# A change to a kernel

A Trainium2 kernel in raw Bass for eight cores. Each change is traced through the code before it is run; then its result is given, and at the end why.

## The inputs

From the reference program:

~~~python
D_MODEL = 2048
BATCH = 8
SEQ = 2048
DEPTH = 1
D_MIX = D_MODEL
A_HEADS = 8
A_HEAD_DIM = D_MIX // 2 // A_HEADS
A_WIDTH = A_HEADS * A_HEAD_DIM
CHUNK = 128
B_WIDTH = D_MIX - A_WIDTH
CONV_W = 3
IN_COLS = 2 * A_WIDTH + 3 * B_WIDTH
N_GROUPS = 4
EXPERTS_PER_GROUP = 8
N_EXPERTS = N_GROUPS * EXPERTS_PER_GROUP
TOP_K = 2
D_EXPERT = D_MODEL // 4
MOE_BLOCK = 128
N_MOD = 6
EPS = 1e-6
def setup_inputs(seed: int = 0) -> dict:
    key = jax.random.key(seed)
    ks = jax.random.split(key, 24)
    f32 = jnp.float32
    nrm = lambda k, shape, sc: jax.random.normal(k, shape, f32) * sc
    L = DEPTH
    return {
        "x": jax.random.normal(ks[0], (BATCH, SEQ, D_MODEL), f32),
        "c": jax.random.normal(ks[1], (BATCH, D_MODEL), f32),
        "w_ada": nrm(ks[2], (L, D_MODEL, N_MOD * D_MODEL), 0.5 * D_MODEL ** -0.5),
        "b_ada": nrm(ks[3], (L, N_MOD * D_MODEL), 0.02),
        "norm1_g": 1.0 + nrm(ks[4], (L, D_MODEL), 0.02),
        "w_in": nrm(ks[5], (L, D_MODEL, IN_COLS), D_MODEL ** -0.5),
        "w_out": nrm(ks[6], (L, D_MIX, D_MODEL), D_MIX ** -0.5),
        "gmlp_w_s": nrm(ks[7], (L, A_HEADS, CHUNK, CHUNK), CHUNK ** -0.5),
        "gmlp_b_s": 1.0 + nrm(ks[8], (L, A_HEADS, CHUNK), 0.02),
        "gmlp_v_gain": 1.0 + nrm(ks[9], (L, A_HEADS, A_HEAD_DIM), 0.02),
        "conv_w": nrm(ks[10], (L, CONV_W, B_WIDTH), CONV_W ** -0.5),
        "conv_b": nrm(ks[11], (L, B_WIDTH), 0.02),
        "norm2_g": 1.0 + nrm(ks[12], (L, D_MODEL), 0.02),
        "w_router_group": nrm(ks[13], (L, D_MODEL, N_GROUPS), D_MODEL ** -0.5),
        "b_router_group": nrm(ks[14], (L, N_GROUPS), 0.01),
        "w_router_expert": nrm(ks[15], (L, D_MODEL, N_EXPERTS), D_MODEL ** -0.5),
        "b_router_expert": nrm(ks[16], (L, N_EXPERTS), 0.01),
        "w_gate_up": nrm(ks[17], (L, N_EXPERTS, D_MODEL, 2 * D_EXPERT), D_MODEL ** -0.5),
        "w_down": nrm(ks[18], (L, N_EXPERTS, D_EXPERT, D_MODEL), D_EXPERT ** -0.5),
        "w_ada_final": nrm(ks[19], (D_MODEL, 2 * D_MODEL), 0.5 * D_MODEL ** -0.5),
        "b_ada_final": nrm(ks[20], (2 * D_MODEL,), 0.02),
        "norm_f_g": 1.0 + nrm(ks[21], (D_MODEL,), 0.02),
    }
~~~

## The kernel

This version passes the check below. Parts that the changes do not touch are left out, as marked.

~~~python
import contextlib
import numpy as np
import concourse.bass as bass
import concourse.mybir as mybir
from concourse.bass_utils import run_bass_kernel_spmd
F32 = mybir.dt.float32
BF16 = mybir.dt.bfloat16
I32 = mybir.dt.int32
AF = mybir.ActivationFunctionType
ALU = mybir.AluOpType
AX = mybir.AxisListType
EPS = 1e-6
BIG = 30000.0
D, S, AW, BW = 2048, 2048, 1024, 1024
NG, EPG, DE, TN = 4, 8, 512, 512
H = AW // 128
NE = NG * EPG
NR = NG + NE
KD = D // 128
NT = S // 128
TPQ = TN // 128
NQ = S // TN
BWC = BW // 128
KE = DE // 128
UT = 256
NU = NE + (2 * S - NE) // UT
NPC = 6
PIECE = KD * 256
NRING = 4
LEAD = 2
NHG = 4
# ... lines 32 to 37 stand in the diff
class Count:
    def __init__(self):
        self.n = 0
    def now(self):
        return self.n
# ... lines 43 to 45 left out
class Plan:
    def __init__(self):
        self.number, self.bank, self.emptied, self.before = {}, {}, {}, {}
# ... lines 49 to 51 left out
    def group(self, key, by):
        g = len(self.number)
        self.number[key] = g + 1
        self.bank[key] = g % 6
        self.before[key] = self.of_bank[g % 6]
        self.n[by] += 1
        self.emptied[key] = (by, self.n[by])
        self.of_bank[g % 6] = key
    def rows(self, place):
# ... lines 61 to 68 stand in the diff
                self.rows(("v", qd, t))
            for h in (2 * qd, 2 * qd + 1):
                for tq in range(NQ):
                    self.group(("u", h, tq), "act")
# ... lines 73 to 93 left out
def row_halves(place):
    part, i, t = place
    if part == "v":
        return {5: (5 * i,), 10: (5 * i + 1,), 15: (5 * i + 2,)}.get(t, ())
    if part == "u":
        return (5 * (i // 2) + 3 + i % 2,) if t == 1 else ()
    return (20 + 7 * (i // 2) + 4 * (i % 2) + t,) if t < 3 or i % 2 == 0 else ()
def build():
    nc = bass.Bass("TRN2", target_bir_lowering=False)
    def din(name, shape, dt=F32):
# ... lines 104 to 110 stand in the diff
    n2g_d = din("norm2_g", [8, 256])
    w_in_d = din("w_in", [40, 128, KD * 128])
    w_out_d = din("w_out", [4, 128, KD * 512])
    wsT_d = din("wsT", [128, H * 128])
    bs_d = din("b_s", [H * 128])
    vg_d = din("v_gain", [128, H])
    cw_d = din("conv_w_pk", [128, 3 * BWC])
    cbias_d = din("conv_b_pk", [128, BWC])
    wr_d = din("wr", [128, KD * NR])
    rb_d = din("rb", [NR])
    wgu_d = din("w_gate_up", [NE, 128, 4, PIECE])
    wdn_d = din("w_down", [NE, 128, 2, PIECE])
    w_adaf_d = din("w_ada_final", [16, 128, KD * 256])
    b_adaf_d = din("b_ada_final", [16, 256])
    nfg_d = din("norm_f_g", [8, 256])
    ident_d = din("ident", [128, 128])
    triu_d = din("triu", [128, 128])
    triu0_d = din("triu0", [128, 128])
    ecst_d = din("ecst", [128, NE])
    rec_d = din("rec", [128, NT * 2 * 4], I32)
    unit_d = din("unit", [128, 2, NU])
    wrow_d = din("wrow", [128, NU * NPC])
    pid_d = din("pid", [128, 2])
# ... lines 134 to 139 left out
    plan = Plan()
    es = contextlib.ExitStack()
    with es:
        def sb(name, shape, dt=F32, stack=es):
            return stack.enter_context(nc.sbuf_tensor(name, list(shape), dt))
        def sem(name):
            return es.enter_context(nc.semaphore(name))
        pe, act, dve, pool, sp = nc.tensor, nc.scalar, nc.vector, nc.gpsimd, nc.sync
        identb = sb("identb", [128, 128], BF16)
        recs = sb("recs", [128, NT, 2, 4], I32)
# ... lines 150 to 153 left out
        rstd = sb("rstd", [128, 3, NT])
        big = sb("big", [128, 32768], BF16)
        thru = sb("thru", [128, 24576], BF16)
        bigf, thruf = big[:].bitcast(F32), thru[:].bitcast(F32)
        stage = [bigf[:, i * PIECE:(i + 1) * PIECE] for i in range(4)] + [thruf[:, i * PIECE:(i + 1) * PIECE] for i in range(2)]
        psT = es.enter_context(nc.psum_tensor("psT", [128, KD * 128], BF16))
        ps = [es.enter_context(nc.psum_tensor(f"ps{i}", [128, 512], F32)) for i in range(6)]
# ... lines 161 to 170 stand in the diff
        row_in, gain_in, row_ready, row_out = (sem(n) for n in ("row_in", "gain_in", "row_ready", "row_out"))
        wout_full, vec_in = [sem(f"wout_full{j}") for j in range(4)], [sem(f"vec_in{j}") for j in range(3)]
        x1_done, h2_ready = sem("x1_done"), sem("h2_ready")
        x1_out, h2_out = [sem(f"x1_out{j}") for j in range(3)], [sem(f"h2_out{j}") for j in range(2)]
        g_shift, g_exp, e_diff, e_exp = sem("g_shift"), sem("g_exp"), sem("e_diff"), sem("e_exp")
        chosen, place_ready, scattered = sem("chosen"), sem("place_ready"), sem("scattered")
        w_pre, w_in_place = sem("w_pre"), [sem(f"w_in_place{j}") for j in range(NPC)]
        gate2_in, hg_clear = sem("gate2_in"), sem("hg_clear")
        tk_full, hg_full = [sem(f"tk_full{j}") for j in range(4)], [sem(f"hg_full{j}") for j in range(NHG)]
        cast_a, cast_d = sem("cast_a"), sem("cast_d")
        htr_done, hgT_a, hgT_b, gu_done = sem("htr_done"), sem("hgT_a"), sem("hgT_b"), sem("gu_done")
        silu_done, act_done, dn_done, y_done = sem("silu_done"), sem("act_done"), sem("dn_done"), sem("y_done")
        y_out = [sem(f"y_out{j}") for j in range(NY)]
        mod_in, yy_full, x1_full = sem("mod_in"), [sem(f"yy_full{j}") for j in range(NEND)], [sem(f"x1_full{j}") for j in range(NEND)]
        pair_done, summed, f_squared, f_meaned, f_rooted, f_ready = (
            sem(n) for n in ("pair_done", "summed", "f_squared", "f_meaned", "f_rooted", "f_ready"))
        out_done = [sem(f"out_done{j}") for j in range(NEND)]
        chained = Count()
        def step(ins):
            return ins._wait_ge(chain, chained.now()).then_inc(chain, chained.up())
# ... lines 191 to 195 left out
        with contextlib.ExitStack() as s2:
            triub = sb("triub", [128, 128], BF16, s2)
            onesb = sb("onesb", [128, 128], BF16, s2)
            ecst = sb("ecst_t", [128, NE], F32, s2)
            unit = sb("unit_t", [128, 2, NU], F32, s2)
            wrow = sb("wrow_t", [128, NU, NPC], F32, s2)
            pid = sb("pid_t", [128, 2], F32, s2)
            cw = sb("cw", [128, 3, BWC], F32, s2)
            cbias = sb("cbias", [128, BWC], F32, s2)
            vgain = sb("vgain", [128, H], F32, s2)
            wrb = sb("wrb", [128, KD, NR], BF16, s2)
            rbb = sb("rbb", [128, NR], F32, s2)
            cact = sb("cact", [128, KD], F32, s2)
            cactb = sb("cactb", [128, KD], BF16, s2)
            bcol = sb("bcol", [128, 2 * KD], F32, s2)
            ncol = sb("ncol", [128, KD], F32, s2)
            mod1 = sb("mod1", [128, 2 * KD], F32, s2)
# ... lines 213 to 223 left out
            h1T = turn[:].rearrange("p (k t) -> p k t", t=S)
            yT = big[:].rearrange("p (k t) -> p k t", t=S)
            late = bigf[:, 8192:]
            wmT = late[:, 0:1024].rearrange("p (h t) -> p h t", t=128)
            bsb = late[:, 1024:2048].rearrange("p (h t) -> p h t", t=128)
            vt = [late[:, 2048 + 256 * j:2304 + 256 * j] for j in range(2)]
            vsq = late[:, 2560:2816]
            vsum, vrt = late[:, 2816:2848], late[:, 2848:2880]
            mk0 = late[:, 2880:3008]
# ... lines 233 to 242 stand in the diff
            cv = [tmp[:, 2056 + 512 * j:2568 + 512 * j] for j in range(2)]
            otmp = tmp[:, 0:1024]
            h2b = [tmp[:, 1024 * (j + 1):1024 * (j + 2)].bitcast(BF16) for j in range(2)]
            wout = [thru[:, 8192 * og:8192 * (og + 1)].rearrange("p (k n) -> p k n", n=512) for og in range(3)]
# ... lines 247 to 253 left out
            mi = spare[:, 3400:3400 + NE].bitcast(I32)
            mu = spare[:, 3440:3440 + NE]
            cum = [spare[:, 3480 + 64 * j:3480 + 64 * j + 2 * NE] for j in range(2)]
            widf = spare[:, 3072:3072 + NPC * NU].rearrange("p (u c) -> p u c", c=NPC)
# ... lines 258 to 269 stand in the diff
            def piece_columns(i):
                if i < 16:
                    qd, j = divmod(i, 4)
                    return 8 + 2 * qd + j if j < 2 else 2 * qd + j - 2
                jj, j = divmod(i - 16, 3)
                return (24, 32, 16)[j] + jj
            def piece_group(i):
                if i < 16:
                    qd, j = divmod(i, 4)
                    return plan.number[("v", qd, NT - 1) if j < 2 else ("u", 2 * qd + j - 2, NQ - 1)]
                jj, j = divmod(i - 16, 3)
# ... lines 281 to 303 stand in the diff
                def pieces(upto):
                    while nxt.now() < min(upto, 40):
                        pool_piece(nxt.now())
                        nxt.up()
                for qd in range(4):
# ... lines 309 to 321 left out
                for og in range(4):
                    if og == 0:
                        pool.wait_ge(mm_done, plan.number["row", NROW - 1])
                    elif og == 1:
                        pool.wait_ge(mm_done, max(piece_group(36), plan.number["z", H - 1, NQ - 1]))
                    else:
                        pool.wait_ge(mm_done, in_done)
                    pool.dma_start(out=wout[og].rearrange("p k n -> p (k n)"), in_=w_out_d[og]).then_inc(wout_full[og], 16)
                pool.wait_ge(list_empty, 16)
                for ti in range(NT):
                    pool.wait_ge(place_ready, 2 * (ti // TPQ + 1))
                    for kk in range(2):
                        pool.indirect_dma_start(out=list_d, out_offset=bass.IndirectOffsetOnAxis(ap=place[:, ti, kk:kk + 1], axis=0),
                                                in_=recs[:, ti, kk, :], in_offset=None).then_inc(scattered, 16)
                pool.wait_ge(scattered, 32 * 16)
            def sp_row(n):
                if n > 0:
                    sp.wait_ge(row_ready, n)
                sp.dma_start(out=rbias[0:1, :], in_=row_source(n)[1]).then_inc(row_in, 16)
                if row_gain(n) is not None:
# ... lines 342 to 362 stand in the diff
                    sp_row(n)
                sp.wait_ge(row_out, 16 * NROW)
                sp.wait_ge(mm_done, in_done)
                for j, (vec, v) in enumerate(((gate1b, 0), (sh2b, 1), (gv2b, 2))):
                    sp.dma_start(out=vec, in_=modv_d[v].partition_broadcast(128)).then_inc(vec_in[j], 16)
                    sp.dma_start(out=xq[j], in_=x_d[j * 128:(j + 1) * 128, :]).then_inc(x_full[j], 16)
                for t in range(NT):
                    rows = slice(t * 128, (t + 1) * 128)
                    sp.wait_ge(x1_done, t + 1)
                    sp.dma_start(out=x1_d[rows, :], in_=xq[t % 3]).then_inc(x1_out[t % 3], 16)
                    sp.wait_ge(h2_ready, t + 1)
                    sp.dma_start(out=h2_d[rows, :], in_=h2b[t % 2]).then_inc(h2_out[t % 2], 16)
                    if t + 3 < NT:
                        sp.wait_ge(x1_out[t % 3], 16 * (t // 3 + 1))
                        sp.dma_start(out=xq[t % 3], in_=x_d[(t + 3) * 128:(t + 4) * 128, :]).then_inc(x_full[t % 3], 16)
                sp.wait_ge(mm_done, plan.number["o", NT - 1, 3])
                for i in range(NPC):
                    sp.dma_start(out=stage[i], in_=wgu_d[0, :, i, :] if i < 4 else wdn_d[0, :, i - 4, :]).then_inc(w_pre, 16)
                for j in range(3):
# ... lines 382 to 389 stand in the diff
                act.activation(out=rstd[:, st, t:t + 1], in_=rstd[:, st, t:t + 1], func=AF.Sqrt).then_inc(rooted, 1)
            def act_turned(st, t):
# ... lines 392 to 422 stand in the diff
                            act.activation(out=yT[:, h, tq * TN:(tq + 1) * TN], in_=ps[plan.bank["u", h, tq]][:], func=AF.Gelu_apprx_tanh).then_inc(emptied["act"], 1)
                            if h % 2 == 0 and tq == 1:
                                act.wait_ge(v_meaned, qd + 1)
                                act.activation(out=vrt, in_=vrt, func=AF.Sqrt).then_inc(v_rooted, 1)
                for jj in range(BWC):
                    for tq in range(NQ):
                        n = NQ * jj + tq
                        act.wait_ge(mm_done, plan.number["c", jj, tq])
                        if jj == 0 and tq == 0:
                            act.wait_ge(list_empty, 16)
                        if n >= 2:
                            act.wait_ge(emptied["dve"], plan.emptied["x", (n - 2) // NQ, (n - 2) % NQ][1])
                        act.activation(out=cT[n % 2], in_=ps[plan.bank["c", jj, tq]][:], func=AF.Copy).then_inc(emptied["act"], 1)
# ... lines 436 to 450 left out
            def dve_norm(st, t):
                dve.wait_ge(squared, NT * st + t + 1)
                dve.tensor_scalar(out=rstd[:, st, t:t + 1], in0=ssum[:, st, t:t + 1], scalar1=1.0 / D, scalar2=EPS, op0=ALU.mult,
                                  op1=ALU.add).then_inc(meaned, 1)
                dve.wait_ge(rooted, NT * st + t + 1)
                dve.reciprocal(out=rstd[:, st, t:t + 1], in_=rstd[:, st, t:t + 1]).then_inc(chain, chained.up())
            def dve_turned(st, t):
                dve.wait_ge(tr_done, NT * st + t + 1)
                out = h1T[:, hk:, t * 128:(t + 1) * 128] if st == 0 else h2T[:, hk:, :]
                dve.tensor_copy(out=out, in_=psT[:, hk * 128:].rearrange("p (k t) -> p k t", t=128)).then_inc(turned_d, 1)
            gains = Count()
            def dve_row(n):
                key = ("row", n)
                dve.wait_ge(mm_done, plan.number[key])
                dve.wait_ge(row_in, 16 * (n + 1))
                if n > 0:
                    dve.wait_ge(row_out, 16 * n)
                dve.tensor_tensor(out=rowv[0:1, :], in0=ps[plan.bank[key]][0:1, :256], in1=rbias[0:1, :], op=ALU.add).then_inc(emptied["dve"], 1)
                dve.wait_ge(emptied["dve"], plan.emptied[key][1])
                if row_gain(n) is not None:
                    gains.up()
                    dve.wait_ge(gain_in, 16 * gains.now())
                    step(dve.scalar_tensor_tensor(out=rowv[0:1, :], in0=rowv[0:1, :], scalar=1.0, in1=rgain[0:1, :], op0=ALU.add, op1=ALU.mult))
                    dve.wait_ge(chain, chained.now())
                dve.engine_nop().then_inc(row_ready, 1)
            def dve_v(qd, t):
                key = ("v", qd, t)
                dve.wait_ge(emptied["act"], plan.emptied[key][1])
                step(dve.tensor_tensor(out=vsq, in0=vt[t % 2], in1=vt[t % 2], op=ALU.mult))
                if t == 0 and qd > 0:
                    dve.wait_ge(mm_done, plan.number["z", 2 * qd - 1, NQ - 1])
                dve.tensor_copy(out=vn[:, t, :], in_=vt[t % 2]).then_inc(v_used, 1)
                step(dve.tensor_reduce(out=vsum[:, 2 * t:2 * t + 2], in_=vsq.rearrange("p (h d) -> p h d", d=128), axis=AX.X, op=ALU.add))
# ... lines 484 to 490 left out
            def dve_z(h, tq):
                key = ("z", h, tq)
                cs = slice(tq * TN, (tq + 1) * TN)
# ... lines 494 to 500 left out
            def dve_conv(jj, tq):
                n = NQ * jj + tq
                j = n % 2
                cs = slice(tq * TN, (tq + 1) * TN)
# ... lines 505 to 521 left out
            def dve_out(t, og):
                key = ("o", t, og)
                cs = slice(og * 512, (og + 1) * 512)
# ... lines 525 to 532 left out
            def dve_h2(t):
# ... lines 534 to 540 left out
                for c in range(2):
                    cs = slice(c * 1024, (c + 1) * 1024)
# ... lines 543 to 592 left out
            def dve_units():
# ... lines 594 to 624 left out
                step(dve.tensor_tensor(out=rowf, in0=base[:, 1:].unsqueeze(2).to_broadcast([128, NU, 2]),
                                       in1=pid[:].unsqueeze(1).to_broadcast([128, NU, 2]), op=ALU.add))
                step(dve.tensor_copy(out=rowidx[:], in_=rowf))
                step(dve.tensor_tensor(out=far[:, 1:], in0=cur[:, 1:], in1=cur[:, :NU], op=ALU.is_equal))
                for c0, c1, n in ((0, 4, 4), (4, 6, 2)):
                    step(dve.tensor_scalar(out=base[:, 1:], in0=cur[:, 1:], scalar1=float(128 * n), scalar2=None, op0=ALU.mult))
# ... lines 631 to 671 stand in the diff
                        dve_row(n)
                    dve.wait_ge(v_rooted, qd + 1)
                    step(dve.reciprocal(out=vrt, in_=vrt))
                    dve_fold(2 * qd)
                    dve_fold(2 * qd + 1)
# ... lines 677 to 683 left out
                for jj in range(BWC):
                    for tq in range(NQ):
                        dve_conv(jj, tq)
                        for n in row_halves(("b", jj, tq)):
                            dve_row(n)
                for t in range(NT + 2):
# ... lines 690 to 696 stand in the diff
                        key = ("logit", t - 2)
                        dve.wait_ge(mm_done, plan.number[key])
                        dve.tensor_tensor(out=lg[:, (t - 2) % TPQ, :], in0=ps[plan.bank[key]][:, :NR], in1=rbb[:], op=ALU.add
                                          )._wait_ge(chain, chained.now()).then_inc(emptied["dve"], 1)
# ... lines 701 to 707 left out
                    if 1 <= t <= NT:
                        if t >= 2:
                            dve.wait_ge(mm_done, plan.number["logit", t - 2])
# ... lines 711 to 715 left out
            def bank(key):
                if plan.before[key] is not None:
                    by, count = plan.emptied[plan.before[key]]
                    pe.wait_ge(emptied[by], count)
                return ps[plan.bank[key]]
            def pe_group(key, n, pairs):
                b = bank(key)
                for k, (lhsT, rhs) in enumerate(pairs):
                    m = pe.matmul(b[:, :n], lhsT=lhsT, rhs=rhs, start=(k == 0), stop=(k == len(pairs) - 1))
                m.then_inc(mm_done, 1)
            def pe_piece(i):
# ... lines 727 to 733 stand in the diff
                m.then_inc(mm_done, 1)
            def pe_turn(st, t):
                pe.wait_ge(normed if st == 0 else h2_ready, t + 1)
                n = NT * st + t
                if n >= 1:
                    pe.wait_ge(turned_a, n)
                    pe.wait_ge(turned_d, n)
                src = xn[t % 2] if st == 0 else h2b[t % 2]
                for k in range(KD):
                    m = pe.transpose(out=psT[:, k * 128:(k + 1) * 128], in_=src[:, k * 128:(k + 1) * 128], identity=identb[:])
                m.then_inc(tr_done, 1)
# ... lines 745 to 747 left out
            def pe_rank(j):
                pe.wait_ge(chosen, j + 1)
                b = bank(("rank", j))
                for tt in range(TPQ):
                    ti = TPQ * j + tt
# ... lines 753 to 782 stand in the diff
                            pe_group(("u", h, tq), 512, [(ring[:, s, k, :], h1T[:, k, tq * TN:(tq + 1) * TN]) for k in range(KD)])
                            for n in row_halves(("u", h, tq)):
                                pe_row(n)
                        pe.wait_ge(v_folded, h + 1)
                        for tq in range(NQ):
# ... lines 788 to 791 left out
                            m.then_inc(mm_done, 1)
# ... lines 793 to 799 left out
                pe.wait_ge(y_ready, NQ * H)
                pe.wait_ge(emptied["dve"], plan.emptied["b", BWC - 1, NQ - 1][1])
# ... lines 802 to 825 left out
        with contextlib.ExitStack() as s4:
            ring = [sb(f"ring{j}", [128, PIECE], BF16, s4) for j in range(NRING - 1)] + [thru[:, 5 * PIECE:6 * PIECE]]
# ... lines 828 to 945 left out
            def dve_moe():
# ... lines 947 to 954 left out
                for g in range(NG_):
# ... lines 956 to 968 left out
                    if i >= 4:
                        for b in range(2):
                            n = 2 * u + b
                            for o in range(2):
                                d = 8 * u + 4 * (i - 4) + 2 * b + o
                                cs = slice((2 * (i - 4) + o) * 512, (2 * (i - 4) + o + 1) * 512)
# ... lines 975 to 979 left out
            def pe_turn(n):
                pe.wait_ge(hg_full[n % NHG], 16 * (n // NHG + 1))
                if n >= 1:
                    pe.wait_ge(hgT_a, n)
                    pe.wait_ge(hgT_b, n)
                for k in range(KD):
                    m = pe.transpose(out=psT[:, k * 128:(k + 1) * 128], in_=hg[n % NHG][:, k * 128:(k + 1) * 128], identity=identb[:])
                m.then_inc(htr_done, 1)
# ... lines 988 to 1031 left out
        with contextlib.ExitStack() as s5:
# ... lines 1033 to 1061 left out
            def dve_sum(ti):
                j = ti % NEND
                dve.wait_ge(x1_full[j], 16 * (ti // NEND + 1))
                for o in range(4):
                    n = 4 * ti + o
                    cs = slice(o * 512, (o + 1) * 512)
# ... lines 1068 to 1102 left out
def _tile_w(w, cw):
    K_, N_ = w.shape
    return np.ascontiguousarray(w.reshape(K_ // 128, 128, N_ // cw, cw).transpose(2, 1, 0, 3), dtype=np.float32)
def host_shared(w_ada, b_ada, norm1_g, w_in, w_out, gmlp_w_s, gmlp_b_s, gmlp_v_gain, conv_w, conv_b, norm2_g,
                w_router_group, b_router_group, w_router_expert, b_router_expert, w_gate_up, w_down, w_ada_final,
                b_ada_final, norm_f_g, **_):
    def f(a):
        return np.ascontiguousarray(a, dtype=np.float32)
# ... lines 1111 to 1117 stand in the diff
        "b_s": f(gmlp_b_s[0].reshape(-1)), "v_gain": f(gmlp_v_gain[0].T),
        "conv_w_pk": f(conv_w[0].reshape(3, BWC, 128).transpose(2, 0, 1).reshape(128, -1)),
        "conv_b_pk": f(conv_b[0].reshape(BWC, 128).T),
        "norm2_g": f(norm2_g[0].reshape(8, 256)),
        "wr": f(np.concatenate([w_router_group[0], w_router_expert[0]], axis=1).reshape(KD, 128, NR).transpose(1, 0, 2).reshape(128, -1)),
# ... lines 1123 to 1130 left out
        "ecst": np.tile((np.arange(NE) * S).astype(np.float32)[None, :], (128, 1)),
        "rec": np.ascontiguousarray(np.stack([np.stack([tok, 2 * tok + kk, 0 * tok, 0 * tok], axis=-1) for kk in range(2)], axis=2
                                             ).reshape(128, -1).astype(np.int32)),
        "unit": np.ascontiguousarray(np.tile(np.stack([np.arange(NU) + 1, np.arange(NU) * NU])[None], (128, 1, 1)).astype(np.float32)),
        "wrow": np.ascontiguousarray(np.tile(np.concatenate([4 * p + np.arange(4)[None, :], 2 * p + np.arange(2)[None, :]], axis=1)[:, None, :],
# ... lines 1136 to 1154 left out
~~~

## The check

Each version is built for the chip and then run in the instruction-level simulator with its race detector on. The run must end, and the outputs must be finite and agree with the reference within bounds. A version can fail by a data race, a semaphore race, a deadlock, NaN or inf, wrong values, a read of memory that it has not written, or a refusal by the build. The simulator fills memory that was never written with NaN and refuses most reads of bytes that still belong to an earlier tile. The race detector takes semaphore waits and drains, with what follows from them, as order. Queue order serves between TensorE's matmuls and transposes, except in the row-tile case below; on another engine it does not order a compute instruction's write after an earlier compute instruction's read, whatever the distance. It also counts as data races, when nothing orders them, two engines on one PSUM bank and 32-partition quadrant, reads included; two matmuls from different row tiles of one tiling mode into one bank and quadrant; and two Pool instructions in which different Q7 cores both read or both write the same 16 partitions, the cores being counted from each operand's start partition. A wait on an engine's compute instruction covers its earlier compute instructions. Most reads of SBUF or PSUM bytes last written under another tensor's name are refused, padding included.

## Change 1, to the kernel above

~~~diff
--- before.py
+++ after.py
@@ -32,6 +32,7 @@
 NY = 4
 FAR = 1.0e6
 NCOL = 16
+NCP = 32
 NCONST = 14
 NEND = 4
 NONE = 2 * S
@@ -61,8 +62,6 @@
         for n in row_halves(place):
             self.group(("row", n), "dve")
     def order(self):
-        for i in range(NCOL):
-            self.group(("col", i), "dve")
         for qd in range(4):
             for t in range(NT):
                 self.group(("v", qd, t), "act")
@@ -104,7 +103,8 @@
         return nc.dram_tensor(name, list(shape), dt, kind="ExternalInput").ap()
     x_d = din("x", [S, D])
     c_d = din("c_pk", [128, KD])
-    w_ada_d = din("w_ada", [48, 128, KD * 256])
+    w_col_d = din("w_col", [NCP, 128, KD * 128])
+    w_ada_d = din("w_ada", [32, 128, KD * 256])
     bcol_d = din("b_col", [128, 2 * KD])
     ncol_d = din("n_col", [128, KD])
     b_ada_d = din("b_ada", [48, 256])
@@ -161,10 +161,11 @@
         phase_end = sem("phase_end")
         c_in, sp_const, pool_const, setup, list_empty = (sem(n) for n in ("c_in", "sp_const", "pool_const", "setup", "list_empty"))
         c_act, cols_ready, mm_done, tr_done = (sem(n) for n in ("c_act", "cols_ready", "mm_done", "tr_done"))
+        col_full, col_cast_a, col_cast_d, col_used = [sem(f"col_full{j}") for j in range(4)], sem("col_cast_a"), sem("col_cast_d"), sem("col_used")
         emptied = {"act": sem("act_emptied"), "dve": sem("dve_emptied")}
-        half_full, w_full = [sem(f"half_full{j}") for j in range(6)], [sem(f"w_full{j}") for j in range(6)]
+        half_full, w_full = [sem(f"half_full{j}") for j in range(2)], [sem(f"w_full{j}") for j in range(6)]
         chain = sem("dve_chain")
-        x_full = [sem(f"x_full{j}") for j in range(3)]
+        x_full, xa_full = [sem(f"x_full{j}") for j in range(3)], [sem(f"xa_full{j}") for j in range(4)]
         squared, meaned, rooted, normed = (sem(n) for n in ("squared", "meaned", "rooted", "normed"))
         turned_a, turned_d, modded_a, modded_d = (sem(n) for n in ("turned_a", "turned_d", "modded_a", "modded_d"))
         v_used, v_meaned, v_rooted, v_folded, y_ready = (sem(n) for n in ("v_used", "v_meaned", "v_rooted", "v_folded", "y_ready"))
@@ -233,10 +234,12 @@
             ztmp = [late[:, 3072 + 512 * j:3584 + 512 * j] for j in range(2)]
             wv = [late[:, 4096 + 1024 * j:5120 + 1024 * j].bitcast(BF16).rearrange("p (t q) -> p t q", q=128) for j in range(2)]
             xn = [late[:, 6144 + 1024 * j:7168 + 1024 * j].bitcast(BF16) for j in range(2)]
-            xa = [bigf[:, D * j:D * (j + 1)] for j in range(3)]
-            half = [thru[:, 4096 * j:4096 * (j + 1)].rearrange("p (k n) -> p k n", n=256) for j in range(6)]
+            xa = [bigf[:, D * j:D * (j + 1)] for j in range(4)]
+            half = [thru[:, 4096 * j:4096 * (j + 1)].rearrange("p (k n) -> p k n", n=256) for j in range(2)]
             vn = thru[:, 8192:12288].rearrange("p (t d) -> p t d", d=256)
             ring = thru[:, 12288:24576].rearrange("p (j k n) -> p j k n", j=6, n=128)
+            raw = [thruf[:, 2048 * j:2048 * (j + 1)] for j in range(3)] + [late[:, 4096:6144]]
+            colb = [ring[:, j, :, :] for j in (0, 1, 4, 5)]
             none, identf = tmp[:, 0:2048].bitcast(I32), tmp[:, 2048:2176]
             cT = [tmp[:, 512 * j:512 * (j + 1)] for j in range(2)]
             pre = [tmp[:, 1024 + 516 * j:1538 + 516 * j] for j in range(2)]
@@ -258,12 +261,12 @@
             recf = recs[:].rearrange("p t k f -> p (t k f)").bitcast(F32).rearrange("p (t k f) -> p t k f", k=2, f=4)
             gv1p, sh1p = mod1[:, KD:], mod1[:, :KD]
             hk = KD // 2
-            KA = 11
+            KA = 13
             VEC = ("gate1", "sh2", "gv2", "gate2", "shf", "gvf")
             in_done = plan.number["b", BWC - 1, NQ - 1]
             NROW = 48
             def row_source(n):
-                return (w_ada_d[NCOL + n], b_ada_d[NCOL + n:NCOL + n + 1, :]) if n < 32 else (w_adaf_d[n - 32], b_adaf_d[n - 32:n - 31, :])
+                return (w_ada_d[n], b_ada_d[NCOL + n:NCOL + n + 1, :]) if n < 32 else (w_adaf_d[n - 32], b_adaf_d[n - 32:n - 31, :])
             def row_gain(n):
                 v = VEC[n // 8]
                 return {"gv2": n2g_d, "gvf": nfg_d}[v][n % 8:n % 8 + 1, :] if v in ("gv2", "gvf") else None
@@ -281,23 +284,23 @@
                 return plan.number["cxb"[j], jj, NQ - 1]
             def pool_piece(i):
                 slot = (i + 2) % 6
-                if i < 6:
-                    pool.wait_ge(mm_done, plan.number["col", {0: 15, 1: 10, 2: 11}[slot // 2]])
-                else:
+                if 2 <= i < 6:
+                    pool.wait_ge(col_used, NCP - 4 + (4, 5, 0, 1).index(slot) % 2 + (3 if i < 4 else 1))
+                elif i >= 6:
                     pool.wait_ge(mm_done, piece_group(i - 6))
                 pool.dma_start(out=ring[:, slot, :, :].rearrange("p k n -> p (k n)"), in_=w_in_d[piece_columns(i)]).then_inc(w_full[slot], 16)
             def pool_half(n):
-                pool.wait_ge(mm_done, plan.number[("col", 12 + n) if n < 2 else ("row", n - 2)])
+                if n < 2:
+                    pool.wait_ge((col_cast_d, col_cast_a)[n], NCP // 2)
+                else:
+                    pool.wait_ge(mm_done, plan.number["row", n - 2])
                 pool.dma_start(out=half[n % 2].rearrange("p k n -> p (k n)"), in_=row_source(n)[0]).then_inc(half_full[n % 2], 16)
             def pool_mix():
-                for i in range(NCOL):
-                    if i >= 6:
-                        pool.wait_ge(mm_done, plan.number["col", i - 6])
-                    pool.dma_start(out=half[i % 6].rearrange("p k n -> p (k n)"), in_=w_ada_d[i]).then_inc(half_full[i % 6], 16)
-                    if i == 5:
-                        pool.dma_start(out=triub[:], in_=triu_d).then_inc(pool_const, 16)
-                        pool.dma_start(out=wrb[:].rearrange("p k n -> p (k n)"), in_=wr_d).then_inc(pool_const, 16)
-                for i in range(6):
+                for i in range(2):
+                    pool_piece(i)
+                pool.dma_start(out=triub[:], in_=triu_d).then_inc(pool_const, 16)
+                pool.dma_start(out=wrb[:].rearrange("p k n -> p (k n)"), in_=wr_d).then_inc(pool_const, 16)
+                for i in (4, 5, 2, 3):
                     pool_piece(i)
                 nxt = Count()
                 nxt.n = 6
@@ -342,21 +345,32 @@
                     sp.dma_start(out=rgain[0:1, :], in_=row_gain(n)).then_inc(gain_in, 16)
                 sp.wait_ge(row_ready, n + 1)
                 sp.dma_start(out=modv_d[n // 8:n // 8 + 1, n % 8 * 256:(n % 8 + 1) * 256], in_=rowv[0:1, :]).then_inc(row_out, 16)
+            def sp_x(t):
+                sp.wait_ge(normed, t - 3)
+                sp.dma_start(out=xa[t % 4], in_=x_d[t * 128:(t + 1) * 128, :]).then_inc(xa_full[t % 4], 16)
+            def sp_consts():
+                for out, in_ in ((ecst[:], ecst_d), (pid[:], pid_d), (recs[:].rearrange("p t k f -> p (t k f)"), rec_d), (unit[:], unit_d),
+                                 (wrow[:].rearrange("p u c -> p (u c)"), wrow_d), (wmT.rearrange("p h t -> p (h t)"), wsT_d), (mk0, triu0_d),
+                                 (bsb.rearrange("p h t -> p (h t)"), bs_d.partition_broadcast(128)), (vgain[:], vg_d),
+                                 (cw[:].rearrange("p a b -> p (a b)"), cw_d), (cbias[:], cbias_d), (rbb[:], rb_d.partition_broadcast(128))):
+                    sp.dma_start(out=out, in_=in_).then_inc(sp_const, 16)
             def sp_mix():
                 for out, in_ in ((cact[:], c_d), (identf, ident_d)):
                     sp.dma_start(out=out, in_=in_).then_inc(c_in, 16)
                 for out, in_ in ((bcol[:], bcol_d), (ncol[:], ncol_d)):
                     sp.dma_start(out=out, in_=in_).then_inc(sp_const, 16)
-                for t in range(3):
-                    sp.dma_start(out=xa[t], in_=x_d[t * 128:(t + 1) * 128, :]).then_inc(x_full[t], 16)
-                for out, in_ in ((ecst[:], ecst_d), (pid[:], pid_d), (recs[:].rearrange("p t k f -> p (t k f)"), rec_d), (unit[:], unit_d),
-                                 (wrow[:].rearrange("p u c -> p (u c)"), wrow_d), (wmT.rearrange("p h t -> p (h t)"), wsT_d), (mk0, triu0_d),
-                                 (bsb.rearrange("p h t -> p (h t)"), bs_d.partition_broadcast(128)), (vgain[:], vg_d),
-                                 (cw[:].rearrange("p a b -> p (a b)"), cw_d), (cbias[:], cbias_d), (rbb[:], rb_d.partition_broadcast(128))):
-                    sp.dma_start(out=out, in_=in_).then_inc(sp_const, 16)
-                for t in range(3, NT):
-                    sp.wait_ge(normed, t - 2)
-                    sp.dma_start(out=xa[t % 3], in_=x_d[t * 128:(t + 1) * 128, :]).then_inc(x_full[t % 3], 16)
+                for t in range(4):
+                    sp.dma_start(out=xa[t], in_=x_d[t * 128:(t + 1) * 128, :]).then_inc(xa_full[t], 16)
+                for i in range(NCP):
+                    if i >= 4:
+                        sp.wait_ge((col_cast_d, col_cast_a)[i % 2], (i - 4) // 2 + 1)
+                    sp.dma_start(out=raw[i % 4], in_=w_col_d[i]).then_inc(col_full[i % 4], 16)
+                    if i == 8:
+                        sp_consts()
+                    if i in (24, 28):
+                        sp_x(4 + (i - 24) // 4)
+                for t in range(6, NT):
+                    sp_x(t)
                 sp.wait_ge(setup, 1)
                 sp.dma_start(out=list_d.rearrange("(p n) f -> p (n f)", p=128), in_=none).then_inc(list_empty, 16)
                 for n in range(NROW):
@@ -382,8 +396,6 @@
                     sp.wait_ge(x1_out[j], 16 * len(range(j, NT, 3)))
                 for j in range(2):
                     sp.wait_ge(h2_out[j], 16 * NT // 2)
-            def x_count(t, again):
-                return 16 * (t // 3 + 1 + (len(range(t % 3, NT, 3)) if again else 0))
             def act_norm(st, t, src, junk):
                 act.activation(out=junk, in_=src, func=AF.Square, accum_out=ssum[:, st, t:t + 1]).then_inc(squared, 1)
                 act.wait_ge(meaned, NT * st + t + 1)
@@ -392,31 +404,52 @@
                 act.wait_ge(tr_done, NT * st + t + 1)
                 out = h1T[:, :hk, t * 128:(t + 1) * 128] if st == 0 else h2T[:, :hk, :]
                 act.activation(out=out, in_=psT[:, :hk * 128].rearrange("p (k t) -> p k t", t=128), func=AF.Copy).then_inc(turned_a, 1)
+            def act_x(t):
+                act.wait_ge(xa_full[t % 4], 16 * (t // 4 + 1))
+                if t >= 2:
+                    act.wait_ge(tr_done, t - 1)
+                act_norm(0, t, xa[t % 4], xn[t % 2])
+                if t % 4 or t >= 8:
+                    act_turned(0, t - 1)
+            def act_modulate(tq):
+                cs = slice(tq * TN, (tq + 1) * TN)
+                act.wait_ge(turned_d, TPQ * (tq + 1))
+                for k in range(KA, KD):
+                    act.activation(out=h1T[:, k, cs], in_=h1T[:, k, cs], func=AF.Identity, scale=gv1p[:, k:k + 1], bias=sh1p[:, k:k + 1]).then_inc(modded_a, 1)
+            def act_v(qd, t):
+                n = NT * qd + t
+                act.wait_ge(mm_done, plan.number["v", qd, t])
+                if n >= 2:
+                    act.wait_ge(v_used, n - 1)
+                act.activation(out=vt[t % 2], in_=ps[plan.bank["v", qd, t]][:, :256], func=AF.Gelu_apprx_tanh).then_inc(emptied["act"], 1)
             def act_mix():
                 act.wait_ge(c_in, 32)
                 act.activation(out=cactb[:], in_=cact[:], func=AF.Silu).then_inc(c_act, 1)
                 act.wait_ge(setup, 3)
-                for t in range(NT):
-                    act.wait_ge(x_full[t % 3], x_count(t, False))
-                    if t >= 2:
-                        act.wait_ge(tr_done, t - 1)
-                    act_norm(0, t, xa[t % 3], xn[t % 2])
-                    if t >= 1:
-                        act_turned(0, t - 1)
-                act_turned(0, NT - 1)
+                for t in range(4):
+                    act_x(t)
+                act_turned(0, 3)
+                for i in range(1, NCP, 2):
+                    act.wait_ge(col_full[i % 4], 16 * (i // 4 + 1))
+                    if i >= 4:
+                        act.wait_ge(col_used, i - 3)
+                    act.activation(out=colb[i % 4].rearrange("p k n -> p (k n)"), in_=raw[i % 4], func=AF.Copy).then_inc(col_cast_a, 1)
                 act.wait_ge(cols_ready, 1)
-                for tq in range(NQ):
-                    cs = slice(tq * TN, (tq + 1) * TN)
-                    act.wait_ge(turned_d, TPQ * (tq + 1))
-                    for k in range(KA, KD):
-                        act.activation(out=h1T[:, k, cs], in_=h1T[:, k, cs], func=AF.Identity, scale=gv1p[:, k:k + 1], bias=sh1p[:, k:k + 1]).then_inc(modded_a, 1)
+                act_modulate(0)
+                for t in range(4, NT + 2):
+                    if t < NT:
+                        act_x(t)
+                    elif t == NT:
+                        act_turned(0, NT - 1)
+                    if t >= 8 and t % 4 == 0:
+                        act_modulate(t // 4 - 1)
+                    if t % 4 == 1:
+                        for tt in range(t - 5, t - 1):
+                            act_v(0, tt)
                 for qd in range(4):
                     for t in range(NT):
-                        n = NT * qd + t
-                        act.wait_ge(mm_done, plan.number["v", qd, t])
-                        if n >= 2:
-                            act.wait_ge(v_used, n - 1)
-                        act.activation(out=vt[t % 2], in_=ps[plan.bank["v", qd, t]][:, :256], func=AF.Gelu_apprx_tanh).then_inc(emptied["act"], 1)
+                        if qd > 0:
+                            act_v(qd, t)
                     for h in (2 * qd, 2 * qd + 1):
                         for tq in range(NQ):
                             act.wait_ge(mm_done, plan.number["u", h, tq])
@@ -631,41 +664,61 @@
                     step(dve.scalar_tensor_tensor(out=base[:, 1:], in0=far[:, 1:], scalar=FAR, in1=base[:, 1:], op0=ALU.mult, op1=ALU.add))
                     step(dve.tensor_tensor(out=widf[:, :, c0:c1], in0=base[:, 1:].unsqueeze(2).to_broadcast([128, NU, n]), in1=wrow[:, :, c0:c1], op=ALU.add))
                 step(dve.tensor_copy(out=widx[:], in_=widf))
+            def dve_x(t):
+                dve_norm(0, t)
+                if t >= 2:
+                    dve.wait_ge(tr_done, t - 1)
+                dve.tensor_scalar(out=xn[t % 2], in0=xa[t % 4], scalar1=rstd[:, 0, t:t + 1], scalar2=None, op0=ALU.mult
+                                  )._wait_ge(chain, chained.now()).then_inc(normed, 1)
+                if t % 4 or t >= 8:
+                    dve_turned(0, t - 1)
+            def dve_modulate(tq):
+                cs = slice(tq * TN, (tq + 1) * TN)
+                dve.wait_ge(turned_a, TPQ * (tq + 1))
+                dve.wait_ge(turned_d, TPQ * (tq + 1))
+                for k in range(KA):
+                    dve.tensor_scalar(out=h1T[:, k, cs], in0=h1T[:, k, cs], scalar1=gv1p[:, k:k + 1], scalar2=sh1p[:, k:k + 1],
+                                      op0=ALU.mult, op1=ALU.add).then_inc(modded_d, 1)
             def dve_mix():
                 dve.memset(none, NONE).then_inc(setup, 1)
                 dve.memset(onesb[:], 1.0).then_inc(setup, 1)
                 dve.memset(ssum[:], 0.0).then_inc(setup, 1)
                 dve.wait_ge(c_in, 32)
                 dve.tensor_copy(out=identb[:], in_=identf).then_inc(setup, 1)
-                for t in range(NT):
-                    dve_norm(0, t)
-                    if t >= 2:
-                        dve.wait_ge(tr_done, t - 1)
-                    dve.tensor_scalar(out=xn[t % 2], in0=xa[t % 3], scalar1=rstd[:, 0, t:t + 1], scalar2=None, op0=ALU.mult
-                                      )._wait_ge(chain, chained.now()).then_inc(normed, 1)
-                    if t == 0:
-                        dve.wait_ge(sp_const, 16 * NCONST)
-                        step(dve.tensor_tensor(out=wmT, in0=wmT, in1=mk0.unsqueeze(1).to_broadcast([128, H, 128]), op=ALU.mult))
-                    dve.wait_ge(mm_done, plan.number["col", t])
-                    dve.tensor_tensor(out=mod1[:, 2 * t:2 * t + 2], in0=ps[plan.bank["col", t]][:, 0:2], in1=bcol[:, 2 * t:2 * t + 2], op=ALU.add).then_inc(emptied["dve"], 1)
-                    if t >= 1:
-                        dve_turned(0, t - 1)
-                dve_turned(0, NT - 1)
+                for t in range(4):
+                    dve_x(t)
+                dve_turned(0, 3)
+                for i in range(0, NCP, 2):
+                    dve.wait_ge(col_full[i % 4], 16 * (i // 4 + 1))
+                    if i >= 4:
+                        dve.wait_ge(col_used, i - 3)
+                    dve.tensor_copy(out=colb[i % 4].rearrange("p k n -> p (k n)"), in_=raw[i % 4]).then_inc(col_cast_d, 1)
+                dve.wait_ge(col_used, NCP)
+                dve.wait_ge(sp_const, 16 * NCONST)
+                step(dve.tensor_tensor(out=mod1[:], in0=ps[5][:, 0:NCP], in1=bcol[:], op=ALU.add))
                 dve.scalar_tensor_tensor(out=gv1p, in0=gv1p, scalar=1.0, in1=ncol[:], op0=ALU.add, op1=ALU.mult
-                                         )._wait_ge(emptied["dve"], NCOL).then_inc(cols_ready, 1)
+                                         )._wait_ge(chain, chained.now()).then_inc(cols_ready, 1)
                 dve.wait_ge(cols_ready, 1)
-                for tq in range(NQ):
-                    cs = slice(tq * TN, (tq + 1) * TN)
-                    dve.wait_ge(turned_a, TPQ * (tq + 1))
-                    dve.wait_ge(turned_d, TPQ * (tq + 1))
-                    for k in range(KA):
-                        dve.tensor_scalar(out=h1T[:, k, cs], in0=h1T[:, k, cs], scalar1=gv1p[:, k:k + 1], scalar2=sh1p[:, k:k + 1],
-                                          op0=ALU.mult, op1=ALU.add).then_inc(modded_d, 1)
+                dve_modulate(0)
+                for t in range(4, NT + 2):
+                    if t < NT:
+                        dve_x(t)
+                    elif t == NT:
+                        dve_turned(0, NT - 1)
+                    if t >= 8 and t % 4 == 0:
+                        dve_modulate(t // 4 - 1)
+                    if t % 4 == 1:
+                        for tt in range(t - 5, t - 1):
+                            dve_v(0, tt)
+                            for n in row_halves(("v", 0, tt)):
+                                dve_row(n)
+                step(dve.tensor_tensor(out=wmT, in0=wmT, in1=mk0.unsqueeze(1).to_broadcast([128, H, 128]), op=ALU.mult))
                 for qd in range(4):
-                    for t in range(NT):
-                        dve_v(qd, t)
-                        for n in row_halves(("v", qd, t)):
-                            dve_row(n)
+                    if qd > 0:
+                        for t in range(NT):
+                            dve_v(qd, t)
+                            for n in row_halves(("v", qd, t)):
+                                dve_row(n)
                     dve.tensor_scalar(out=vrt, in0=vsum, scalar1=1.0 / 128, scalar2=EPS, op0=ALU.mult, op1=ALU.add
                                       )._wait_ge(chain, chained.now()).then_inc(v_meaned, 1)
                     for n in row_halves(("u", 2 * qd, 1)):
@@ -690,7 +743,7 @@
                     if t < NT:
                         if t == 0:
                             dve.wait_ge(vec_in[0], 16)
-                        dve.wait_ge(x_full[t % 3], x_count(t, True))
+                        dve.wait_ge(x_full[t % 3], 16 * (t // 3 + 1))
                         for og in range(2):
                             dve_out(t, og)
                     if t >= 2:
@@ -727,7 +780,7 @@
                 pe.wait_ge(w_full[(i + 2) % 6], 16 * (i // 6 + 1))
                 return (i + 2) % 6
             def pe_row(n):
-                pe.wait_ge(half_full[n % 2], 16 * (3 + n // 2 + 1))
+                pe.wait_ge(half_full[n % 2], 16 * (n // 2 + 1))
                 b = bank(("row", n))
                 for k in range(KD):
                     m = pe.matmul(b[0:1, :256], lhsT=cactb[:, k:k + 1], rhs=half[n % 2][:, k, :], start=(k == 0), stop=(k == KD - 1))
@@ -753,30 +806,39 @@
                     for pt in range(ti + 1):
                         m = pe.matmul(b[:, tt * NE:(tt + 1) * NE], lhsT=onesb[:] if pt < ti else triub[:], rhs=A_all[:, pt, :], start=(pt == 0), stop=(pt == ti))
                 m.then_inc(mm_done, 1)
+            def pe_v(qd, t, s):
+                b = bank(("v", qd, t))[:, :256].rearrange("p (j n) -> p j n", n=128)
+                for k in range(KD):
+                    m = pe.matmul(b, lhsT=h1T[:, k, t * 128:(t + 1) * 128], rhs=ring[:, s:s + 2, k, :], start=(k == 0), stop=(k == KD - 1))
+                m.then_inc(mm_done, 1)
+                for n in row_halves(("v", qd, t)):
+                    pe_row(n)
             def pe_mix():
                 pe.wait_ge(c_act, 1)
                 pe.wait_ge(setup, 4)
-                for i in range(NCOL):
-                    pe.wait_ge(half_full[i % 6], 16 * (i // 6 + 1))
-                    b = bank(("col", i))
-                    for j in range(2):
-                        for k in range(KD):
-                            m = pe.matmul(b[:, j:j + 1], lhsT=half[i % 6][:, k, j * 128:(j + 1) * 128], rhs=cactb[:, k:k + 1], start=(k == 0), stop=(k == KD - 1))
-                    m.then_inc(mm_done, 1)
-                    pe_turn(0, i)
+                for t in range(4):
+                    pe_turn(0, t)
+                for i in range(NCP):
+                    pe.wait_ge((col_cast_d, col_cast_a)[i % 2], i // 2 + 1)
+                    for k in range(KD):
+                        m = pe.matmul(ps[5][:, i:i + 1], lhsT=colb[i % 4][:, k, :], rhs=cactb[:, k:k + 1], start=(k == 0), stop=(k == KD - 1))
+                    m.then_inc(col_used, 1)
+                s = pe_piece(0)
+                pe_piece(1)
+                for t in range(4, NT + 2):
+                    if t < NT:
+                        pe_turn(0, t)
+                    if t % 4 == 1:
+                        pe.wait_ge(modded_a, (KD - KA) * (t // 4))
+                        pe.wait_ge(modded_d, KA * (t // 4))
+                        for tt in range(t - 5, t - 1):
+                            pe_v(0, tt, s)
                 for qd in range(4):
-                    s = pe_piece(4 * qd)
-                    pe_piece(4 * qd + 1)
-                    for t in range(NT):
-                        if qd == 0 and t % TPQ == 0:
-                            pe.wait_ge(modded_a, (KD - KA) * (t // TPQ + 1))
-                            pe.wait_ge(modded_d, KA * (t // TPQ + 1))
-                        b = bank(("v", qd, t))[:, :256].rearrange("p (j n) -> p j n", n=128)
-                        for k in range(KD):
-                            m = pe.matmul(b, lhsT=h1T[:, k, t * 128:(t + 1) * 128], rhs=ring[:, s:s + 2, k, :], start=(k == 0), stop=(k == KD - 1))
-                        m.then_inc(mm_done, 1)
-                        for n in row_halves(("v", qd, t)):
-                            pe_row(n)
+                    if qd > 0:
+                        s = pe_piece(4 * qd)
+                        pe_piece(4 * qd + 1)
+                        for t in range(NT):
+                            pe_v(qd, t, s)
                     for h in (2 * qd, 2 * qd + 1):
                         s = pe_piece(4 * qd + 2 + h % 2)
                         for tq in range(NQ):
@@ -1111,7 +1173,7 @@
     p = np.arange(128)[:, None]
     tok = np.arange(NT)[None, :] * 128 + p
     return {
-        "w_ada": _tile_w(w_ada[0], 256).reshape(48, 128, -1), "b_ada": f(b_ada[0].reshape(48, 256)),
+        "w_col": _tile_w(w_ada[0, :, :2 * D], 128).reshape(NCP, 128, -1), "w_ada": _tile_w(w_ada[0, :, 2 * D:], 256).reshape(32, 128, -1), "b_ada": f(b_ada[0].reshape(48, 256)),
         "b_col": f(b_ada[0, :2 * D].reshape(2 * KD, 128).T), "n_col": f(norm1_g[0].reshape(KD, 128).T),
         "w_in": _tile_w(w_in[0], 128).reshape(40, 128, -1), "w_out": _tile_w(w_out[0], 512).reshape(4, 128, -1),
         "wsT": f(gmlp_w_s[0].transpose(2, 0, 1).reshape(128, -1)),
~~~

### Trace

1. Hunks in order.
 - `NCP = 32`; the sixteen `("col", i)` groups leave `order`, so group numbers start at `("v", 0, 0)`.
 - Inputs: `w_col_d` is new, `w_ada_d` shrinks to 32.
 - Semaphores: `col_full`, `col_cast_a`, `col_cast_d`, `col_used`, `xa_full` are new; `half_full` shrinks to 2.
 - Buffers: `xa` has 4 slots, `half` 2; `raw` lies over thruf 0..6144 and late 4096..6144; `colb` is ring slots 0, 1, 4, 5.
 - `KA = 13`; `row_source` is re-indexed.
 - Pool: new waits in `pool_piece` and `pool_half`, new piece order.
 - SP: column loads, `sp_x`, `sp_consts`, all before the rows.
 - ACT and DVE: four tokens tiles, casts, modulation, then turns mixed with `act_v`/`dve_v` and rows.
 - `x_count` goes; the `xq` wait is now `16 * (t // 3 + 1)`.
 - PE: the columns go to `ps[5]`, quarter 0 of v is mixed with the turns; `pe_row` counts from 1.
 - Host: `w_col` and `w_ada` are tiled apart.

2. Do the host shapes agree? `_tile_w(..., 128)` gives [32, 128, 16, 128], flattened to 2048 = KD*128, which is `raw`'s width. `w_ada` from column 4096 on gives 16 pieces per 4096 columns, 32 in all; old piece 16+n began at the same column, and `b_ada_d[NCOL + n]` keeps 48 rows. Column i of `ps[5]` holds features 128i..128i+127, as does `b_col`. These match.

3. Does a cast ring slip? SP reload i waits for `(i - 4) // 2 + 1` casts of i's parity. For i=4 that is 1 (cast 0); for i=17, 7 (odd casts 1..13); for i=31, 14 (last is 27). Each is exactly cast i-4. A cast at i>=4 waits `col_used >= i - 3`, which is matmul i-4. PE waits for `i // 2 + 1` of the parity, the cast of i itself. `col_full[i % 4]` has one DMA outstanding and is awaited at 16*(i//4+1). Sound.

4. Pool overwriting `colb`: pieces 4, 5, 2, 3 go to slots 0, 1, 4, 5. The waits work out as 28+0+1=29, 28+1+1=30, 28+0+3=31, 28+1+3=32. The last columns in those slots are 28, 29, 30, 31, so each count is the first safe one. Pieces 0 and 1 use slots 2 and 3, which no column touches.

5. Pool overwriting `raw`: `half[0]` is thru 0..4096 bf16, that is thruf 0..2048 = `raw[0]`, cast by DVE only; `half[1]` is `raw[1]`, cast by ACT only. The waits for 16 casts of each engine cover this. `raw[2]` is `vn`, first written by `dve_v(0, 0)`; DVE has by then passed `dve.wait_ge(col_used, NCP)`, which covers its own cast reads through PE. The same wait covers `raw[3]` against `wv`.

6. Is `ps[5]` safe outside the plan? Each column is a finished group before the next `start`, and by the Trainium skill's PSUM page a first matmul clears bits, not data, so earlier columns stay. DVE reads 0:32 after `col_used` 32. The next writer of bank 5 is `("v", 0, 5)` (group 5); PE first waits `modded_d >= 13`, and the modulation follows `cols_ready`, which waits on the chain of that read. Ordered.

7. Are all sixteen turns copied once? `if t % 4 or t >= 8` gives turns 0, 1, 2 at t=1..3, then the explicit 3; none at t=4; 4, 5, 6 at t=5..7; 7 at t=8, and so on; 15 at t=16. Each occurs once on ACT and on DVE. `xn` reuse waits `tr_done >= t - 1`. The `xa` reload waits `normed >= t - 3`, which is the DVE read of tile t-4, itself after ACT's Square.

8. Do the constants add up? `sp_const` receives 2 + 12 = 14 DMAs, matching `NCONST`. The `wmT` masking sits after quarter 0's v groups; the `vrt` instruction after it waits on `chained.now()`, so it precedes the fold. For `xq`, `x_full` now counts only `xq` loads, and `t // 3 + 1` fits.

9. The removed structure put all the norms before any row; now rows are handled between norms. Which waits tie SP to DVE here? SP issues in this order: column loads with `sp_x(4)` and `sp_x(5)`, then
 `for t in range(6, NT): sp_x(t)`
 then `list_empty`, then `sp_row(n)`. Each `sp_x(t)` starts with `sp.wait_ge(normed, t - 3)`. DVE raises `normed` once per `dve_x`.

 DVE by hand: tiles 0..3 give normed 4. At t=4, normed 5. At t=5, normed 6, then `dve_v(0, 0..3)`; `row_halves(("v", 0, t))` is empty for t=0..3. At t=6, 7, 8, normed becomes 7, 8, 9. At t=9, `dve_x(9)` makes 10, and then the `t % 4 == 1` branch runs tt in range(4, 8).

 At tt=5, `row_halves` returns `(5 * 0,)` = (0,), so `dve_row(0)` is next. Its lines are `dve.wait_ge(mm_done, plan.number[key])` and `dve.wait_ge(row_in, 16 * (n + 1))`, hence row_in >= 16.

10. Can `row_in` reach 16 then? The printed code increments it in `sp_row`, `.then_inc(row_in, 16)`, reached by SP only after `sp_x(15)`. With normed at 10: `sp_x(13)` needs 10 and goes; `sp_x(14)` needs 11 and stops. The eleventh `normed` comes from `dve_x(10)`, which stands in DVE's program after `dve_row(0)`. So DVE waits for SP's row 0 bias, and SP waits for DVE's tile 10.

 Could another engine free it? ACT at t=10 does the Square of tile 10 (already loaded, as `sp_x(10)` needed 7) but then waits `meaned` from DVE. PE's turn 10 waits `normed >= 11`. Pool issues no row bias in its printed lines. Lines 309 to 321 are left out and belong to the Pool function; the cycle is between SP and DVE, whose printed orders are complete here. The stop does not depend on DMA speed.

11. Is anything met earlier on the same path? PE's row 0 waits `half_full[0] >= 16`; `pool_half(0)` needs 16 DVE casts, long done. `sp_x(4)` at i=24 needs normed 1 and `sp_x(5)` needs 2; both have been reached before the casts. The column phase and first v block therefore run through.

12. Weighing: the rings, the aliasing of `raw`, `half`, `vn` and `colb`, and the use of bank 5 all close. The cycle of steps 9 and 10 occurs on every schedule: DVE sits at `row_in >= 16` with normed at 10 while SP sits at `normed >= 11`. The forecast is a deadlock in quarter 0, at the first row.

Verdict before the run: it deadlocks (chance of passing: 3 in 100).

### Result

The version deadlocked.

~~~text
DeadlockException: Deadlock detected!
simulate(): machine quiescent with 5 timeline(s) still parked — deadlock:
  Core 0: SP waits for DVE, DVE waits for SP.
  Core 0: SP is stuck at I-143 (EventSemaphore, just before kernel.py:350): normed (Sem138) is 10 and must be >= 11. DVE I-1610 (TensorScalarPtr, kernel.py:671) would add 1, but comes 17 instructions after I-1593, where DVE is stuck; 5 more instructions would add to it.
  Core 0: DVE is stuck at I-1593 (EventSemaphore, just before kernel.py:501): row_in (Sem148) is 0 and must be >= 16. SP I-149 (DMACopy, kernel.py:343) would add 16, but comes 6 instructions after I-143, where SP is stuck; 47 more instructions would add to it.
  Core 0: PE is stuck at I-4245 (EventSemaphore, just before kernel.py:796): normed (Sem138) is 10 and must be >= 11. DVE I-1610 (TensorScalarPtr, kernel.py:671) would add 1, but comes 17 instructions after I-1593, where DVE is stuck; 5 more instructions would add to it.
  Core 0: PL is stuck at I-484 (EventSemaphore, just before kernel.py:297): mm_done (Sem108) is 9 and must be >= 13. PE I-4339 (Matmult, kernel.py:812) would add 1, but comes 94 instructions after I-4245, where PE is stuck; 347 more instructions would add to it.
  Core 0: ACT is stuck at I-881 (EventSemaphore, just before kernel.py:402): meaned (Sem136) is 10 and must be >= 11. DVE I-1606 (TensorScalarPtr, kernel.py:486) would add 1, but comes 13 instructions after I-1593, where DVE is stuck; 21 more instructions would add to it.
~~~

## Trying a fix

Steps 9 and 10 already found this fault: SP's `normed` 10 against 11 is `sp_x(14)`, and DVE's `row_in` 0 against 16 is `dve_row(0)`. The repair can issue `sp_row(0)` between `sp_x(13)` and `sp_x(14)`, keeping the mixed rows. PE, ACT and Pool wait behind this cycle.

~~~diff
--- before.py
+++ after.py
@@ -371,8 +371,10 @@
                         sp_x(4 + (i - 24) // 4)
                 for t in range(6, NT):
+                    if t == 14:
+                        sp_row(0)
                     sp_x(t)
                 sp.wait_ge(setup, 1)
                 sp.dma_start(out=list_d.rearrange("(p n) f -> p (n f)", p=128), in_=none).then_inc(list_empty, 16)
-                for n in range(NROW):
+                for n in range(1, NROW):
                     sp_row(n)
                 sp.wait_ge(row_out, 16 * NROW)
~~~

`sp_x(13)` needs `normed` 10, which DVE raises before row 0, and `row_ready` 1 needs no tile past 9. DVE then reaches 11 and 12 for the last two loads, and 14 before row 1. Each row is still issued once, in order. The risk is a hidden race: row 0 now touches `rbias` and `rowv`, whose placement is not printed, while token tiles are still in use. The ring and bank counts recount cleanly, so a pass is likely. Chance of passing: 85 in 100.

The patched version passed the check.

The run confirms the new order on SP: the check passes, though the patched version was not run on a chip. It cures the fault and keeps the mixed norms, rows and v groups. The patch adds no new bound to `sp_x(14)`, since `normed` 11 comes after row 0 on DVE in any case. Row 0's bias is now issued before `sp_x(14)` instead of after `sp_x(15)`; it still stands behind the wait for `normed` 10, though it needs no norm. No other place needs mending.

## Why change 1 failed

In the starting kernel SP also issued all the token loads before its first row, but DVE ended all sixteen norms before its first row. The deciding rule is in the Trainium skill, page "Trainium Architecture — The Big Picture": each engine has its own instruction stream, and engines synchronize only through semaphores, so an engine held at an unmet wait does not reach its later increments. A chip would hang as well, since the cycle depends on no timing (not run there).

The trace in hindsight. Steps 9 and 10 decided it, and they hold. The run also bears out step 11: the column phase and the first v block ran, and `mm_done` at 9 (eight v groups and row 0) shows that PE finished row 0. Step 10 left the unprinted Pool lines 309 to 321 aside; the message counts SP's I-149 and 47 more adders to `row_in`, which are the 48 rows of `sp_row`, so that doubt is settled. The doubts closed in steps 3 to 8 are borne out in the simulator by the patched version, which keeps those lines.

To carry over. When one engine's loop is reordered to mix two kinds of work, compare its new order with the order in which the queue that feeds both issues them: here, count how many `normed` increments precede the first wait on `row_in`, against how many SP must see before it issues the row.
